# A change to a kernel

A Trainium2 kernel in raw Bass. Each change is traced through the code before it is run; then its result is given, and at the end why.

## The inputs

From the reference program:

~~~python
D_MODEL = 2048
BATCH = 1
SEQ = 256
DEPTH = 1
RET_HEADS = 8
RET_DK = 128
RET_DV = 256
RET_CHUNK = 128
ROPE_BASE = 10000.0
SWA_Q_HEADS = 16
SWA_KV_HEADS = 4
SWA_HEAD_DIM = 64
SWA_WINDOW = 128
SWA_BLOCK = 128
D_FF = 5632
CONV_WIDTH = 3
RMS_EPS = 1e-6
RET_QK_W = RET_HEADS * RET_DK
RET_V_W = RET_HEADS * RET_DV
SWA_Q_W = SWA_Q_HEADS * SWA_HEAD_DIM
SWA_KV_W = SWA_KV_HEADS * SWA_HEAD_DIM
IN_WIDTHS = (RET_QK_W, RET_QK_W, RET_V_W, RET_V_W, SWA_Q_W, SWA_KV_W, SWA_KV_W, D_MODEL, D_MODEL)
IN_WIDTH = sum(IN_WIDTHS)
IN_SPLITS = tuple(int(s) for s in np.cumsum(IN_WIDTHS)[:-1])
kernel_name = "hybrid_retention_swa_sink_convffn"
_drawn_inputs = setup_inputs
def setup_inputs(seed: int = 0) -> dict:
    key = jax.random.key(seed)
    ks = jax.random.split(key, 16)
    f = jnp.float32
    L = DEPTH
    def nrm(k, shape, scale):
        return jax.random.normal(k, shape, f) * scale
    return {
        "x": jax.random.normal(ks[0], (BATCH, SEQ, D_MODEL), f),
        "g_pre_mix": 1.0 + nrm(ks[1], (L, D_MODEL), 0.02),
        "w_in": nrm(ks[2], (L, D_MODEL, IN_WIDTH), D_MODEL ** -0.5),
        "w_ret_o": nrm(ks[3], (L, RET_V_W, D_MODEL), RET_V_W ** -0.5),
        "w_swa_o": nrm(ks[4], (L, SWA_Q_W, D_MODEL), SWA_Q_W ** -0.5),
        "w_out": nrm(ks[5], (L, D_MODEL, D_MODEL), D_MODEL ** -0.5),
        "swa_sinks": nrm(ks[6], (L, SWA_Q_HEADS), 0.5),
        "g_post_mix": 1.0 + nrm(ks[7], (L, D_MODEL), 0.02),
        "g_pre_ffn": 1.0 + nrm(ks[8], (L, D_MODEL), 0.02),
        "w_up": nrm(ks[9], (L, D_MODEL, 2 * D_FF), D_MODEL ** -0.5),
        "conv_w": nrm(ks[10], (L, CONV_WIDTH, 2 * D_FF), CONV_WIDTH ** -0.5),
        "conv_b": nrm(ks[11], (L, 2 * D_FF), 0.01),
        "w_down": nrm(ks[12], (L, D_FF, D_MODEL), D_FF ** -0.5),
        "g_post_ffn": 1.0 + nrm(ks[13], (L, D_MODEL), 0.02),
    }
def setup_inputs(seed=0):
    import zlib
    import numpy as np
    out = dict(_drawn_inputs(seed))
    spreads = {}
    factors = {'swa_sinks': 5.094,
     'g_post_mix': 3.433,
     'g_pre_ffn': 3.452,
     'conv_b': 6.883,
     'g_post_ffn': 4.806}
    for name, (base, spread) in spreads.items():
        noise = np.random.default_rng([zlib.crc32(name.encode()), seed]).standard_normal(out[name].shape)
        drawn = base * np.exp(spread * noise) if base else spread * noise
        out[name] = __import__('jax').numpy.asarray(drawn.astype(out[name].dtype))
    for name, factor in factors.items():
        out[name] = (out[name] * factor).astype(out[name].dtype)
    return out
~~~

## The kernel

This version passes the check below. Parts that the changes do not touch are left out, as marked.

~~~python
from contextlib import ExitStack
import numpy as np
import concourse.bass as bass
from concourse import mybir
ALU = mybir.AluOpType
ACT = mybir.ActivationFunctionType
AX = mybir.AxisListType
F32 = mybir.dt.float32
F32R = mybir.dt.float32r
I32 = mybir.dt.int32
P = 128
D_MODEL = 2048
SEQ = 256
TT = SEQ // P
KT = D_MODEL // P
RET_HEADS, RET_DK, RET_DV = 8, 128, 256
SWA_HEADS, SWA_KV, SWA_DH, WINDOW = 16, 4, 64, 128
D_FF = 5632
EPS = 1e-6
NB = 512
CHUNK = 2048
HALF = CHUNK // 2
RAW_SLOTS = 4
HALF_SLOTS = 4
SK_AT = 0
SV_AT = SK_AT + SWA_KV * SWA_DH
RQ_AT = SV_AT + SWA_KV * SWA_DH
RK_AT = RQ_AT + RET_HEADS * RET_DK
RV_AT = RK_AT + RET_HEADS * RET_DK
SQ_AT = RV_AT + RET_HEADS * RET_DV
RG_AT = SQ_AT + SWA_HEADS * SWA_DH
GR_AT = RG_AT + RET_HEADS * RET_DV
GS_AT = GR_AT + D_MODEL
PROJ_W = GS_AT + D_MODEL
PROJ_BLOCKS = PROJ_W // NB
G_MERGE = PROJ_BLOCKS
G_OUT = G_MERGE + 6
G_UP = G_OUT + 4
UP_GROUPS = D_FF // 256
G_DOWN = G_UP + UP_GROUPS
DOWN_GROUPS = D_FF // (4 * P)
GROUPS = G_DOWN + DOWN_GROUPS
H_MERGE, H_OUT, H_UP, H_DOWN = (8 * g for g in (G_MERGE, G_OUT, G_UP, G_DOWN))
FF_TILES = D_FF // P
FILL_H = 0
FILL_SWA = FILL_H + KT // 2
FILL_RET = FILL_SWA + 4
FILL_MIX = FILL_RET + KT // 2
FILL_H2 = FILL_MIX + KT // 2
VECTOR_PIECES = ((0, 0, 1024), (1, 0, 512), (1, 512, 512), (1, 1536, 512), (1, 1024, 256))
POOL_PIECES = ((0, 1024, 512), (0, 1536, 512), (1, 1280, 256))
MASKED = -3.0e38
RSQRT_MAGIC = float(0x5F3759DF - (3 << 23) - (1 << 31))
def fill_bank(f):
    return 4 + f % 4
def build(nc, weights, x, ident_g_pre, g_ffn, g_post_mix, g_post_ffn, sinks, conv, decay, rope, band, out):
    with ExitStack() as ctx:
        base = (nc.sbuf_base + 31) // 32 * 32
        def place(name, shape, dt, at):
            return nc.alloc_sbuf_tensor_at(name, shape, dt, offset=base + at)
        def sem(name):
            return ctx.enter_context(nc.semaphore(name))
        RAW_AT = 0
        HI_AT = RAW_AT + RAW_SLOTS * CHUNK * 4
        LO_AT = HI_AT + HALF_SLOTS * HALF * 4
        XT_AT = LO_AT + HALF_SLOTS * HALF * 4
        NAT0_AT = XT_AT + KT * 2 * SEQ * 4
        NAT1_AT = NAT0_AT + PROJ_W * 4
        X_AT = NAT1_AT + PROJ_W * 4
        SMALL_AT = X_AT + TT * D_MODEL * 4
# ... lines 71 to 73 left out
        xt = place("xt", [P, KT, 2, SEQ], F32R, XT_AT)
        nat = place("nat", [P, TT, PROJ_W], F32, NAT0_AT)
        x_in = place("x_in", [P, TT, D_MODEL], F32, X_AT)
        decay_sb = place("decay_sb", [P, RET_HEADS, 2 * P], F32, X_AT)
        rope_sb = place("rope_sb", [P, 2, 2, TT, 64], F32, X_AT + 8192)
        qk_rot = place("qk_rot", [P, 2, TT, P], F32, X_AT + 10240)
        swa_qk = place("swa_qk", [P, 2, TT, P], F32, X_AT + 12288)
        swa_qk_t = place("swa_qk_t", [P, 2, SEQ], F32, X_AT + 14336)
        gs0, gs1 = NAT0_AT + GS_AT * 4, NAT1_AT + GS_AT * 4
        rot_tmp = place("rot_tmp", [P, 4, 2, TT, 64], F32, gs0)
        qk_t = place("qk_t", [P, 2, SEQ], F32, gs0 + 4096)
        ret_s = place("ret_s", [P, 3 * P], F32, gs0 + 6144)
        swa_p = place("swa_p", [P, 2, 3 * P], F32, gs1)
        swa_pt = place("swa_pt", [P, 2, 3 * P], F32, gs1 + 3072)
        band_sb = place("band_sb", [P, 3 * P], F32, gs1 + 6144)
        gate_t = place("gate_t", [P, 2, TT, NB], F32, NAT0_AT + RQ_AT * 4)
        swa_xt = place("swa_xt", [P, 8, 2, SEQ], F32R, X_AT)
        mix_t = place("mix_t", [P, 2, PROJ_W], F32R, NAT0_AT)
        gain_mix = place("gain_mix", [P, D_MODEL], F32, X_AT)
        x2 = place("x2", [P, TT, D_MODEL], F32, X_AT)
        y_t = place("y_t", [P, FF_TILES, SEQ], F32, NAT0_AT)
        y_split = place("y_split", [P, 2, 4, 2, SEQ], F32R, NAT1_AT)
        gain_ffn = place("gain_ffn", [P, D_MODEL], F32, NAT1_AT + 16384)
        up_lo = place("up_lo", [P, 4, SEQ], F32, NAT1_AT + 24576)
        up_pad = place("up_pad", [P, 4, SEQ + 2], F32, NAT1_AT + 28672)
        conv_o = place("conv_o", [P, 4, SEQ], F32, NAT1_AT + 32800)
        gelu_o = place("gelu_o", [P, 2, SEQ], F32, NAT1_AT + 36896)
        x2_rms_b = place("x2_rms_b", [P, 4, SEQ], F32, NAT1_AT + 38944)
        y_out = place("y_out", [P, TT, D_MODEL], F32, NAT1_AT + 24576)
        small = [SMALL_AT]
        def tile(name, shape):
            at, size = small[0], 4 * int(np.prod(shape[1:]))
            small[0] += (size + 31) // 32 * 32
            return place(name, shape, F32, at)
# ... lines 108 to 114 left out
        x_rms = tile("x_rms", [P, TT])
# ... lines 116 to 126 left out
        tot_ss = tile("tot_ss", [P, TT])
        out_rms = tile("out_rms", [P, TT])
# ... lines 129 to 134 left out
        ps = ctx.enter_context(nc.psum_tensor("ps", [P, 8, NB], F32))
# ... lines 136 to 139 left out
        x_again_landed = sem("x_again_landed")
# ... lines 141 to 148 left out
        fill_lo = sem("fill_lo")
# ... lines 150 to 152 left out
        x_rms_ready = sem("x_rms_ready")
# ... lines 154 to 168 left out
        swa_pt_done = sem("swa_pt_done")
        swa_pt_copied = sem("swa_pt_copied")
        swa_av_done = sem("swa_av_done")
        swa_out = sem("swa_out")
        gate_tanh = sem("gate_tanh")
        ret_gated = sem("ret_gated")
        swa_gate_tanh = sem("swa_gate_tanh")
        swa_merged = sem("swa_merged")
        mixed_ready = sem("mixed_ready")
        last_half_tile0 = sem("last_half_tile0")
        out_squared = sem("out_squared")
        x2_ready = sem("x2_ready")
        x2_squared = sem("x2_squared")
        diag_ready = sem("diag_ready")
        rms_spread = sem("rms_spread")
        rms_copied = sem("rms_copied")
        up_scaled = sem("up_scaled")
        up_low = sem("up_low")
        up_free = sem("up_free")
        tap0 = sem("tap0")
        taps = sem("taps")
        gelu = sem("gelu")
        y_ready = sem("y_ready")
        y_hi = sem("y_hi")
        y_lo = sem("y_lo")
        down_squared = sem("down_squared")
        out_scaled = sem("out_scaled")
        out_rms_ready = sem("out_rms_ready")
        piece_scaled = sem("piece_scaled")
        pool_result = sem("pool_result")
# ... lines 199 to 201 left out
        def pair(f):
            return ps[:, fill_bank(f), :].rearrange("p (q t) -> p q t", q=2)
        def mix_view(kt, n, part):
            at = (kt % 8) * 2 * SEQ
            v = mix_t[:, kt // 8, at:at + n * 2 * SEQ].rearrange("p (q l t) -> p q l t", q=n, l=2)
            return v[:, :, part, :]
        def fill_target(f, part):
            if FILL_MIX <= f < FILL_H2:
                return mix_view((f - FILL_MIX) * 2, 2, part)
            target, start = ((xt, FILL_H) if f < FILL_SWA else (swa_xt, FILL_SWA) if f < FILL_RET
                             else (xt, FILL_RET) if f < FILL_MIX else (xt, FILL_H2))
            b = (f - start) * 2
            return target[:, b:b + 2, part, :]
        block = ctx.enter_context(nc.Block())
        @block.sync
        def _(sp):
            xv = x.rearrange("(t p) n -> p t n", p=P)
            wv = weights.rearrange("(g j) p n -> g j p n", j=RAW_SLOTS)
            for k in range(8):
                cols, part = slice(2 * P * k, 2 * P * (k + 1)), slice(k % 2 * HALF, (k % 2 + 1) * HALF)
                sp.dma_start(x_in[:, :, cols], xv[:, :, cols]).then_inc(x_landed[k], 16)
                sp.dma_start(raw[:, k // 2, part], wv[0, k // 2][:, part]).then_inc(first_landed[k], 16)
            with sp.Fori(1, GROUPS) as g:
                for j in range(RAW_SLOTS):
# ... lines 226 to 229 left out
            for n, (t, c, n_cols) in enumerate(VECTOR_PIECES):
                cols = slice(c, c + n_cols)
                sp.wait_ge(result, n + 1)
                sp.dma_start(ov[:, t, cols], y_out[:, t, cols]).then_inc(stored, 16)
            sp.wait_ge(stored, 16 * len(VECTOR_PIECES))
            sp.wait_ge(pool_stored, 16 * len(POOL_PIECES))
        @block.gpsimd
        def _(pool):
            for k, (dst, src) in enumerate(((g_ffn_sb, g_ffn), (sinks_sb, sinks), (conv_sb, conv))):
                pool.dma_start(dst[:], src).then_inc(small_landed[k + 1], 16)
            pool.wait_ge(fill_done, FILL_H + KT // 2)
            pool.wait_ge(x_rms_ready, 1)
            for k, (dst, src) in enumerate(((decay_sb, decay), (rope_sb, rope), (band_sb, band))):
                pool.dma_start(dst[:], src).then_inc(tables_landed[k], 16)
# ... lines 244 to 247 left out
            def rotate(s):
                lo = qk[:, :, :, bass.ds(RET_DK * s, 64)]
                hi = qk[:, :, :, bass.ds(RET_DK * s + 64, 64)]
                for n, (half, table) in enumerate(((lo, 0), (hi, 1), (lo, 1), (hi, 0))):
                    last = pool.tensor_tensor(rot_tmp[:, n], half, rope_sb[:, table], ALU.mult)
                last.then_inc(pool_order, 1)
                pool.wait_ge(pool_order, s + 1)
                pool.tensor_tensor(qk_rot[:, :, :, 0:64], rot_tmp[:, 0], rot_tmp[:, 1], ALU.subtract)
                pool.tensor_tensor(qk_rot[:, :, :, 64:128], rot_tmp[:, 2], rot_tmp[:, 3], ALU.add)\
                    .then_inc(qk_rotated, 1)
            def stage(s, kv, with_k):
                last = pool.tensor_copy(swa_qk[:, 0], nat[:, :, bass.ds(SQ_AT + P * s, P)])
                for a in range(2 * with_k):
                    last = pool.tensor_copy(swa_qk[:, 1, :, 64 * a:64 * a + 64],
                                            nat[:, :, bass.ds(SK_AT + SWA_DH * kv, SWA_DH)])
                last.then_inc(swa_staged, 1)
            def heads(i, first):
                for u in range(2):
                    s = 2 * i + u
                    if not (first and u == 0):
                        pool.wait_ge(ret_t_done, s)
                        pool.wait_ge(qk_rotated, s)
                    rotate(s)
                    if first:
                        pool.wait_ge(z_free, 11 + u)
                    if not (first and u == 0):
                        pool.wait_ge(swa_t_done, s)
                    stage(s, i, u == 0)
            heads(0, True)
            with pool.Fori(1, 4) as i:
                heads(i, False)
            pool.wait_ge(ret_gated, 4)
            pool.dma_start(nat[:, :, RG_AT:GR_AT], x.rearrange("(t p) n -> p t n", p=P))\
                .then_inc(x_again_landed, 16)
            pool.wait_ge(weights_used, H_OUT)
            pool.dma_start(gain_mix[:], g_post_mix).then_inc(gain_mix_landed, 16)
            pool.wait_ge(fill_done, FILL_H2 + 8)
            pool.dma_start(gain_ffn[:], g_post_ffn).then_inc(gain_ffn_landed, 16)
            pool.wait_ge(rms_copied, 1)
            def scale_group():
                pool.tensor_tensor(up_pad[:, :, 2:SEQ + 2], up_lo[:], x2_rms_b[:], ALU.mult)\
                    .then_inc(up_scaled, 1)
            pool.wait_ge(up_free, 2)
            scale_group()
            with pool.Fori(1, UP_GROUPS) as i:
                pool.wait_ge(up_free, i + 2)
                pool.wait_ge(taps, i)
                scale_group()
            for n, (t, c, n_cols) in enumerate(POOL_PIECES):
                cols = slice(c, c + n_cols)
                pool.wait_ge(piece_scaled, n + 1)
                pool.tensor_tensor(y_out[:, t, cols], y_out[:, t, cols], x2[:, t, cols], ALU.add)\
                    .then_inc(pool_result, 1)
        @block.scalar
        def _(act):
            def split_hi(g, k):
                if isinstance(g, int) and g == 0:
                    act.wait_ge(first_landed[k], 16)
                elif k % 2 == 0:
                    act.wait_ge(raw_landed[k // 2], 16 * g)
                if not (isinstance(g, int) and 8 * g + k < HALF_SLOTS):
                    act.wait_ge(weights_used, 8 * g + k - (HALF_SLOTS - 1))
                nc.scalar.activation(w_hi[:, k % HALF_SLOTS, :],
                                     raw[:, k // 2, (k % 2) * HALF:(k % 2 + 1) * HALF],
                                     ACT.Copy).then_inc(hi_ready, 1)
            def high(f, scale=1.0, gain=None):
                act.wait_ge(fill_done, f + 1)
                if gain is None:
                    nc.scalar.activation(fill_target(f, 0), pair(f), ACT.Copy, scale=scale)\
                        .then_inc(fill_hi, 1)
                    return
                kt = 2 * (f % 8) if f < FILL_H2 else 2 * (f - FILL_H2)
                for q in range(2):
                    last = nc.scalar.activation(fill_target(f, 0)[:, q, :], pair(f)[:, q, :], ACT.Copy,
                                                scale=gain[:, kt + q:kt + q + 1])
                last.then_inc(fill_hi, 1)
            def evict(m, bank):
                act.wait_ge(weights_used, 8 * m + 8)
                for t in range(TT):
                    last = nc.scalar.activation(nat[:, t, bass.ds(NB * m, NB)], ps[:, bank + t, :],
                                                ACT.Copy, scale=x_rms[:, t:t + 1])
                last.then_inc(z_free, 1)
            act.dma_start(ident_g_pre_sb[:], ident_g_pre).then_inc(small_landed[0], 16)
            act.wait_ge(ones_ready, 1)
            nc.scalar.activation(swa_m[:], ones[:, 0:4], ACT.Copy).then_inc(z_free, 1)
            act.wait_ge(small_landed[0], 16)
            for k in range(8):
# ... lines 335 to 343 left out
            with act.Fori(0, 5) as i:
                for u in range(2):
                    for k in range(8):
                        split_hi(2 * i + 1 + u, k)
                        if k == 3:
                            act.wait_ge(x_rms_ready, 1)
                            evict(2 * i + u, 2 * u)
            with act.Fori(0, 4) as i:
                for u in range(2):
                    s = 2 * i + u
                    for k in range(8):
                        split_hi(2 * i + 11 + u, k)
                        if k == 3:
                            evict(2 * i + 10 + u, 2 * u)
                            act.wait_ge(ret_t_done, s + 1)
                            nc.scalar.activation(qk_t[:], ps[:, 4, :].rearrange("p (w t) -> p w t", w=2),
                                                 ACT.Copy).then_inc(ret_t_copied, 1)
                            act.wait_ge(swa_t_done, s + 1)
                            new = SEQ * (2 - u)
                            nc.scalar.activation(swa_qk_t[:].rearrange("p w t -> p (w t)")[:, 0:new],
                                                 ps[:, 5, 0:new], ACT.Copy).then_inc(swa_t_copied, 1)
                        if k == 4:
                            act.wait_ge(swa_max, s + 1)
# ... lines 367 to 373 left out
                        if k == 6:
# ... lines 375 to 378 left out
                            nc.scalar.activation(nat[:, :, bass.ds(RV_AT + RET_DV * s, RET_DV)],
                                                 ps[:, 4, :].rearrange("p (t v) -> p t v", t=TT),
                                                 ACT.Copy).then_inc(ret_out, 1)
                        if k == 7:
                            act.wait_ge(swa_pt_done, s + 1)
# ... lines 384 to 386 left out
            for j in range(4):
                for k in range(8):
# ... lines 389 to 392 left out
                    if k == 4:
                        act.wait_ge(z_free, j + 17)
                        nc.scalar.activation(gate_t[:, j % 2], nat[:, :, RG_AT + NB * j:RG_AT + NB * (j + 1)],
                                             ACT.Tanh, scale=0.5).then_inc(gate_tanh, 1)
                    if k == 5:
                        gr = nat[:, :, GR_AT + NB * j:GR_AT + NB * (j + 1)]
                        nc.scalar.activation(gr, gr, ACT.Tanh, scale=0.5)
            for n in range(4):
                for k in range(12):
# ... lines 402 to 411 left out
                    if k == 6:
                        act.wait_ge(z_free, PROJ_BLOCKS + 1)
                        gs = nat[:, :, GS_AT + NB * n:GS_AT + NB * (n + 1)]
                        nc.scalar.activation(gs, gs, ACT.Tanh, scale=0.5).then_inc(swa_gate_tanh, 1)
            def squares(t, nb, bank):
                nc.scalar.activation(nat[:, t, GR_AT + NB * nb:GR_AT + NB * (nb + 1)], ps[:, bank + t, :],
                                     ACT.Square, accum_out=out_ss[:, t, nb:nb + 1]).then_inc(out_squared, 1)
            for p_ in range(2):
                for k in range(16):
                    split_hi(G_OUT + 2 * p_ + k // 8, k % 8)
                    if p_ == 0 and k in (5, 6):
                        high(FILL_MIX + 6 + k - 5, scale=0.5)
                    if p_ == 1 and k == 3:
                        act.wait_ge(weights_used, H_OUT + 16)
                        for nb, bank in ((0, 2), (1, 4)):
                            for t in range(TT):
                                squares(t, nb, bank)
            for k in range(2):
                split_hi(G_UP, k)
            act.wait_ge(weights_used, H_UP - 2)
            for t in range(TT):
                squares(t, 2, 0)
            split_hi(G_UP, 2)
            act.wait_ge(last_half_tile0, 1)
            squares(0, 3, 2)
            act.wait_ge(weights_used, H_UP)
            squares(1, 3, 2)
            split_hi(G_UP, 3)
            act.wait_ge(small_landed[1], 16)
            for k in range(8):
                high(FILL_H2 + k, gain=g_ffn_sb)
                if k in (5, 7):
                    split_hi(G_UP, 4 + k // 7)
            act.wait_ge(x2_ready, 4 * TT)
            for t in range(TT):
                nc.scalar.activation(nat[:, t, GS_AT:PROJ_W], x2[:, t, :], ACT.Square,
                                     accum_out=x2_ss[:, t:t + 1]).then_inc(x2_squared, 1)
            for k in (6, 7):
                split_hi(G_UP, k)
            def up_tile(i, f):
                return 2 * i + f if f < 2 else FF_TILES + 2 * i + f - 2
            def up_group_out(i, k, bank):
                if k == 3:
                    act.wait_ge(weights_used, H_UP + 8 * i + 8)
                    nc.scalar.activation(up_lo[:], ps[:, bank:bank + 4, SEQ:2 * SEQ], ACT.Copy)\
                        .then_inc(up_low, 1)
                if k == 6:
                    act.wait_ge(up_scaled, i + 1)
                    for f in range(4):
                        c = conv_sb[:, bass.ds(up_tile(i, f), 1), :]
                        last = nc.scalar.activation(conv_o[:, f, :], up_pad[:, f, 0:SEQ], ACT.Identity,
                                                    scale=c[:, 0, 0:1], bias=c[:, 0, 3:4])
                    last.then_inc(tap0, 1)
                if k == 7:
# ... lines 466 to 483 left out
            def stage_hi(i, par):
                nc.scalar.activation(y_split[:, par, :, 0, :], y_t[:, bass.ds(4 * i, 4), :], ACT.Copy)\
                    .then_inc(y_hi, 1)
# ... lines 487 to 500 left out
            for i in (9, 10):
                for k in range(8):
                    split_hi(G_DOWN + i, k)
                    if k == 4 and i == 9:
                        stage_hi(10, 0)
            for nb in range(4):
                for t in range(TT):
                    if nb == 3 and t == 0:
                        act.wait_ge(last_half_tile0, 2)
                    else:
                        act.wait_ge(weights_used, H_DOWN + 80 + 2 * nb + 2)
                    nc.scalar.activation(raw[:, nb, t * NB:(t + 1) * NB], ps[:, 2 * nb + t, :], ACT.Square,
                                         accum_out=down_ss[:, t, nb:nb + 1]).then_inc(down_squared, 1)
            act.wait_ge(out_rms_ready, 1)
            for t, c, n_cols in POOL_PIECES:
                cols = slice(c, c + n_cols)
                nc.scalar.activation(y_out[:, t, cols], y_out[:, t, cols], ACT.Copy,
                                     scale=out_rms[:, t:t + 1]).then_inc(piece_scaled, 1)
            for n, (t, c, n_cols) in enumerate(POOL_PIECES):
                cols = slice(c, c + n_cols)
                act.wait_ge(pool_result, n + 1)
                act.dma_start(out.rearrange("(t p) n -> p t n", p=P)[:, t, cols], y_out[:, t, cols])\
                    .then_inc(pool_stored, 16)
        @block.vector
        def _(dve):
            chain = [0]
            def link(ins):
                ins.then_inc(order, 1)
                chain[0] = chain[0] + 1
                dve.wait_ge(order, chain[0])
            def split_lo(g, k):
                dve.wait_ge(hi_ready, 8 * g + k + 1)
                nc.vector.tensor_tensor(w_lo[:, k % HALF_SLOTS, :],
                                        raw[:, k // 2, (k % 2) * HALF:(k % 2 + 1) * HALF],
                                        w_hi[:, k % HALF_SLOTS, :].bitcast(F32), ALU.subtract)\
                    .then_inc(lo_ready, 1)
            def low(f, scale=1.0, gain=None):
                dve.wait_ge(fill_hi, f + 1)
                hi = fill_target(f, 0).bitcast(F32)
                if gain is None:
                    nc.vector.scalar_tensor_tensor(out=fill_target(f, 1), in0=pair(f), scalar=scale, in1=hi,
                                                   op0=ALU.mult, op1=ALU.subtract).then_inc(fill_lo, 1)
                    return
                kt = 2 * (f % 8) if f < FILL_H2 else 2 * (f - FILL_H2)
                for q in range(2):
                    last = nc.vector.scalar_tensor_tensor(
                        out=fill_target(f, 1)[:, q, :], in0=pair(f)[:, q, :],
                        scalar=gain[:, kt + q:kt + q + 1], in1=hi[:, q, :],
                        op0=ALU.mult, op1=ALU.subtract)
                last.then_inc(fill_lo, 1)
            def rsqrt(y, ss, n, width, signal=None):
                v, t = rs_v[:, 0:n], rs_t[:, 0:n]
                link(nc.vector.tensor_scalar(v, ss, 1.0 / width, EPS, ALU.mult, ALU.add))
                link(nc.vector.tensor_scalar(y.bitcast(I32), v.bitcast(I32), -0.5, RSQRT_MAGIC,
                                             ALU.mult, ALU.add))
                for n_, scale in enumerate((64.0, 16.0, 4.0)):
                    link(nc.vector.scalar_tensor_tensor(out=t, in0=y, scalar=scale, in1=y,
                                                        op0=ALU.mult, op1=ALU.mult))
                    link(nc.vector.tensor_tensor(t, t, v, ALU.mult))
                    last = nc.vector.scalar_tensor_tensor(out=y, in0=t, scalar=-3.0, in1=y,
                                                          op0=ALU.add, op1=ALU.mult)
                    if n_ < 2 or signal is None:
                        link(last)
                    else:
                        last.then_inc(signal, 1)
                        dve.wait_ge(signal, 1)
            nc.vector.memset(ones[:], 1.0).then_inc(ones_ready, 1)
            dve.wait_ge(small_landed[0], 16)
            for k in range(8):
                if k >= 2:
                    split_lo(0, k)
                low(FILL_H + k, gain=g_pre_sb)
                if k < 2:
                    split_lo(0, k)
                cols = slice(2 * P * k, 2 * P * (k + 1))
                last = nc.vector.tensor_tensor_reduce(
                    out=nat[:, 0, GS_AT:PROJ_W][:, cols], in0=x_in[:, 0, cols], in1=x_in[:, 0, cols],
                    scale=1.0, scalar=0.0, op0=ALU.mult, op1=ALU.add, accum_out=x_ss[:, 0, k:k + 1])
            link(last)
            for k in range(8):
                split_lo(1, k)
                if k == 1:
                    dve.wait_ge(x_squared, 1)
                    link(nc.vector.tensor_reduce(tot_ss[:], x_ss[:], AX.X, ALU.add))
                    rsqrt(x_rms[:], tot_ss[:], TT, D_MODEL, signal=x_rms_ready)
            with dve.Fori(2, 11) as g:
                for k in range(8):
                    split_lo(g, k)
            dve.wait_ge(tables_landed[0], 16)
            dve.wait_ge(tables_landed[2], 16)
            dve.wait_ge(small_landed[2], 16)
            LINKS = 5
            start = chain[0]
            with dve.Fori(0, 4) as i:
                for u in range(2):
                    s = 2 * i + u
                    chain[0] = 2 * LINKS * i + (start + LINKS * u)
                    for k in range(8):
                        split_lo(2 * i + 11 + u, k)
                        if k == 3:
                            dve.wait_ge(ret_s_done, s + 1)
                            nc.vector.tensor_tensor(ret_s[:, 0:2 * P].rearrange("p (a n) -> p a n", a=1),
                                                    ps[:, 6:7, 0:2 * P],
                                                    decay_sb[:, bass.ds(s, 1), :], ALU.mult)
                            nc.vector.tensor_tensor(ret_s[:, 2 * P:3 * P].rearrange("p (a n) -> p a n", a=1),
                                                    ps[:, 6:7, 2 * P:3 * P],
# ... lines 607 to 658 left out
            def gates(n):
                return (nat[:, :, GR_AT + NB * n:GR_AT + NB * (n + 1)],
                        nat[:, :, GS_AT + NB * n:GS_AT + NB * (n + 1)])
            def merge_swa(n):
                dve.wait_ge(weights_used, H_MERGE + 12 * n + 4)
                dve.wait_ge(swa_gate_tanh, n + 1)
                gs = gates(n)[1]
                nc.vector.scalar_tensor_tensor(out=gs, in0=gs, scalar=1.0, in1=ps[:, 2:4, :],
                                               op0=ALU.add, op1=ALU.mult).then_inc(swa_merged, 1)
            def merge_ret(n):
                dve.wait_ge(weights_used, H_MERGE + 12 * n + 12)
                gr, gs = gates(n)
                link(nc.vector.scalar_tensor_tensor(out=gr, in0=gr, scalar=1.0, in1=ps[:, 0:2, :],
                                                    op0=ALU.add, op1=ALU.mult))
                nc.vector.tensor_tensor(gr, gr, gs, ALU.add).then_inc(mixed_ready, 1)
            for n in range(4):
                for k in range(12):
# ... lines 676 to 687 left out
            def scale_out(t, nb, bank):
                dve.wait_ge(out_squared, 2 * nb + t + 1)
                return nc.vector.tensor_tensor(nat[:, t, GS_AT + NB * nb:GS_AT + NB * (nb + 1)],
                                               ps[:, bank + t, :], gain_mix[:, NB * nb:NB * (nb + 1)],
                                               ALU.mult)
            for p_ in range(2):
                for k in range(16):
                    split_lo(G_OUT + 2 * p_ + k // 8, k % 8)
                    if p_ == 0:
                        if k == 3:
                            merge_ret(3)
                        if k in (5, 6):
                            low(FILL_MIX + 6 + k - 5, scale=0.5)
                    elif k == 3:
                        dve.wait_ge(gain_mix_landed, 16)
                        for nb, bank in ((0, 2), (1, 4)):
                            for t in range(TT):
                                scale_out(t, nb, bank).then_inc(out_scaled, 1)
            for k in range(2):
                split_lo(G_UP, k)
            for t in range(TT):
                scale_out(t, 2, 0)
            split_lo(G_UP, 2)
            link(scale_out(0, 3, 2))
            dve.wait_ge(out_squared, 4 * TT)
            link(nc.vector.tensor_reduce(tot_ss[:], out_ss[:], AX.X, ALU.add))
            rsqrt(out_rms[:], tot_ss[:], TT, D_MODEL)
            dve.wait_ge(x_again_landed, 16)
            def residual(c):
                cols = slice(c * NB, (c + 1) * NB)
                for t in range(TT):
                    nc.vector.scalar_tensor_tensor(out=x2[:, t, cols], in0=nat[:, t, GS_AT:PROJ_W][:, cols],
                                                   scalar=out_rms[:, t:t + 1],
                                                   in1=nat[:, t, RG_AT:GR_AT][:, cols],
                                                   op0=ALU.mult, op1=ALU.add).then_inc(x2_ready, 1)
            residual(0)
            for c in range(4):
                if c < 3:
                    residual(c + 1)
                low(FILL_H2 + 2 * c, gain=g_ffn_sb)
                low(FILL_H2 + 2 * c + 1, gain=g_ffn_sb)
                if c == 1:
                    link(scale_out(1, 3, 2))
                if c > 0:
                    split_lo(G_UP, 2 + c)
            nc.vector.memset(up_pad[:, :, 0:2], 0.0).then_inc(up_free, 1)
            dve.wait_ge(x2_squared, 2)
            rsqrt(x2_rms[:], x2_ss[:], TT, D_MODEL)
            for t in range(TT):
                last = nc.vector.tensor_scalar(diag[:, t, :], ident_sb, x2_rms[:, t:t + 1], None, ALU.mult)
            last.then_inc(diag_ready, 1)
            for k in (6, 7):
                split_lo(G_UP, k)
            def up_tile(i, f):
                return 2 * i + f if f < 2 else FF_TILES + 2 * i + f - 2
            UP_LINKS = 1
            def up_group_out(i, k, bank):
                if k == 3:
                    dve.wait_ge(up_low, i + 1)
                    nc.vector.tensor_tensor(up_lo[:], ps[:, bank:bank + 4, 0:SEQ], up_lo[:],
                                            ALU.add).then_inc(up_free, 1)
                if k == 6:
                    dve.wait_ge(tap0, i + 1)
# ... lines 751 to 759 left out
                if k == 7:
                    dve.wait_ge(gelu, i + 1)
                    nc.vector.tensor_tensor(y_t[:, bass.ds(2 * i, 2), :], conv_o[:, 0:2, :], gelu_o[:],
                                            ALU.mult).then_inc(y_ready, 1)
            start = chain[0]
            for k in range(8):
# ... lines 766 to 774 left out
            def stage_lo(i, par):
                dve.wait_ge(y_hi, i + 1)
                nc.vector.tensor_tensor(y_split[:, par, :, 1, :], y_t[:, bass.ds(4 * i, 4), :],
                                        y_split[:, par, :, 0, :].bitcast(F32), ALU.subtract)\
                    .then_inc(y_lo, 1)
# ... lines 780 to 790 left out
            for i in (9, 10):
                for k in range(8):
                    split_lo(G_DOWN + i, k)
                    if k == 4 and i == 9:
                        stage_lo(10, 0)
            def scale_down(t, nb):
                dve.wait_ge(down_squared, 2 * nb + t + 1)
                return nc.vector.tensor_tensor(y_out[:, t, nb * NB:(nb + 1) * NB], ps[:, 2 * nb + t, :],
                                               gain_ffn[:, nb * NB:(nb + 1) * NB], ALU.mult)
            dve.wait_ge(gain_ffn_landed, 16)
            for nb in range(4):
                for t in range(TT):
                    if (nb, t) != (3, 1):
                        last = scale_down(t, nb)
            link(last)
            dve.wait_ge(down_squared, 4 * TT)
            link(nc.vector.tensor_reduce(tot_ss[:], down_ss[:], AX.X, ALU.add))
            rsqrt(out_rms[:], tot_ss[:], TT, D_MODEL, signal=out_rms_ready)
            link(scale_down(1, 3))
            for t, c, n_cols in VECTOR_PIECES:
                cols = slice(c, c + n_cols)
                nc.vector.scalar_tensor_tensor(out=y_out[:, t, cols], in0=y_out[:, t, cols],
                                               scalar=out_rms[:, t:t + 1], in1=x2[:, t, cols],
                                               op0=ALU.mult, op1=ALU.add).then_inc(result, 1)
        @block.tensor
        def _(pe):
            mm = nc.tensor.matmul
            def products(h, k, left, bank, first, last, wait=None, early=None):
                if wait is not None:
                    pe.wait_ge(*wait)
                pe.wait_ge(lo_ready, h + 1)
                hi, lo = w_hi[:, k % HALF_SLOTS, :], w_lo[:, k % HALF_SLOTS, :]
                for t in range(TT):
                    o = ps[:, bank + t, :]
                    for q in range(2):
                        cols = slice(q * NB, (q + 1) * NB)
                        mm(o, left(q, 0, t), hi[:, cols], start=first and q == 0, stop=False,
                           skip_group_check=True)
                        mm(o, left(q, 0, t), lo[:, cols], start=False, stop=False, skip_group_check=True)
                        ins = mm(o, left(q, 1, t), hi[:, cols], start=False, stop=last and q == 1,
                                 skip_group_check=True)
                    if early is not None and t == 0:
                        ins.then_inc(early, 1)
                ins.then_inc(weights_used, 1)
            def from_xt(kt0):
                return lambda q, part, t: xt[:, kt0 + q, part, t * P:(t + 1) * P]
            def fill(f, source):
                if f >= 4:
                    pe.wait_ge(fill_lo, f - 3)
                for q in range(2):
                    for t in range(TT):
                        o = ps[:, fill_bank(f), q * SEQ + t * P:q * SEQ + (t + 1) * P]
                        ins = nc.tensor.transpose(o, source(q, t), ident_sb)
                ins.then_inc(fill_done, 1)
            def fill_x(b):
                pe.wait_ge(x_landed[b], 16)
                fill(FILL_H + b, lambda q, t: x_in[:, t, (2 * b + q) * P:(2 * b + q + 1) * P])
            def keep_warm(n):
                for _ in range(n):
                    mm(ps[:, 7, 0:P], ones[:], ones[:], start=True, stop=True)
# ... lines 851 to 869 left out
            for k in range(8):
# ... lines 871 to 874 left out
                else:
                    products(k, k, from_xt(2 * k), 0, False, k == 7, wait=(fill_lo, k + 1))
            def projection(m, k, bank):
                wait = (z_free, m) if k == 0 else None
                products(8 * m + k, k, from_xt(2 * k), bank, k == 0, k == 7, wait=wait)
# ... lines 880 to 909 left out
            def retention_out(s):
                pe.wait_ge(ret_masked, s + 1)
                v = [nat[:, t, bass.ds(RV_AT + RET_DV * s, RET_DV)] for t in range(TT)]
                mm(ps[:, 4, 0:RET_DV], ret_s[:, 0:P], v[0], start=True, stop=True)
                mm(ps[:, 4, RET_DV:], ret_s[:, P:2 * P], v[0], start=True, stop=False)
                mm(ps[:, 4, RET_DV:], ret_s[:, 2 * P:3 * P], v[1], start=False, stop=True)\
                    .then_inc(ret_av_done, 1)
            def window_transposes(s):
                pe.wait_ge(swa_exp, s + 1)
                for a in range(2):
                    for j in range(3):
                        cols = slice(j * P, (j + 1) * P)
                        ins = nc.tensor.transpose(ps[:, 7 - 2 * a, cols], swa_p[:, a, cols], ident_sb)
                ins.then_inc(swa_pt_done, 1)
            def window_out(s, kv):
                pe.wait_ge(swa_pt_copied, s + 1)
                v = [nat[:, t, bass.ds(SV_AT + SWA_DH * kv, SWA_DH)] for t in range(TT)]
                for a in range(2):
                    o = [ps[:, 6, SWA_DH * (2 * a + t):SWA_DH * (2 * a + t + 1)] for t in range(TT)]
                    mm(o[0], swa_pt[:, a, 0:P], v[0], start=True, stop=True)
                    mm(o[1], swa_pt[:, a, P:2 * P], v[0], start=True, stop=False)
                    ins = mm(o[1], swa_pt[:, a, 2 * P:3 * P], v[1], start=False, stop=True)
                ins.then_inc(swa_av_done, 1)
# ... lines 933 to 947 left out
            def fill_heads(f):
                at = RV_AT + (f - FILL_RET) * 2 * P if f >= FILL_RET else SQ_AT + (f - FILL_SWA) * 2 * P
                fill(f, lambda q, t: nat[:, t, at + q * P:at + (q + 1) * P])
# ... lines 951 to 956 left out
            def fill_mix(f):
                at = GR_AT + (f - FILL_MIX) * 2 * P
                pe.wait_ge(mixed_ready, (f - FILL_MIX) // 2 + 1)
                fill(f, lambda q, t: nat[:, t, at + q * P:at + (q + 1) * P])
            pe.wait_ge(ret_gated, 4)
            for n in range(4):
                for k in range(12):
# ... lines 964 to 973 left out
                    if k < 4:
                        products(h, k, lambda q, part, t: swa_xt[:, 2 * k + q, part, t * P:(t + 1) * P],
                                 2, k == 0, k == 3, wait=(fill_lo, FILL_SWA + k + 1) if n == 0 else None)
                    else:
                        products(h, k, from_xt(2 * (k - 4)), 0, k == 4, k == 11,
                                 wait=(fill_lo, FILL_RET + k - 4 + 1) if n == 0 else None)
            for p_, banks in enumerate(((2, 4), (0, 2))):
                for k in range(16):
                    group, b, e = k // 4, k // 2 % 2, k % 2
                    kt0 = 4 * group + 2 * e
                    if p_ == 0 and k in (2, 3):
                        fill_mix(FILL_MIX + 6 + k - 2)
                    if k == 0:
                        pe.wait_ge(*((swa_merged, 4) if p_ == 0 else (mixed_ready, 4)))
                    if k == 2:
                        pe.wait_ge(*((fill_lo, FILL_MIX + 6) if p_ == 0 else (out_scaled, TT)))
                    products(H_OUT + 16 * p_ + k, k,
                             lambda q, part, t: mix_view(kt0 + q, 1, part)[:, 0, t * P:(t + 1) * P],
                             banks[b], group == 0 and e == 0, group == 3 and e == 1,
                             wait=(fill_lo, FILL_MIX + kt0 // 2 + 1) if p_ == 0 else None,
                             early=last_half_tile0 if p_ == 1 and k == 15 else None)
            def up_half(i, k, bank):
                if k == 0 and not (isinstance(i, int) and i == 0):
                    pe.wait_ge(up_free, i)
                pe.wait_ge(lo_ready, 8 * i + (H_UP + k + 1))
                hi, lo = w_hi[:, k % HALF_SLOTS, :], w_lo[:, k % HALF_SLOTS, :]
                kt0 = k % 4 * 4
                for q in range(4):
                    kt = kt0 + q
                    for f in range(2):
                        o = ps[:, bank + 2 * (k // 4) + f, :]
                        cols = slice(q * 2 * P + f * P, q * 2 * P + (f + 1) * P)
                        mm(o, hi[:, cols], xt[:, kt, :, :].rearrange("p l t -> p (l t)"),
                           start=kt == 0, stop=False, skip_group_check=True)
                        ins = mm(o[:, 0:SEQ], lo[:, cols], xt[:, kt, 0, :],
                                 start=False, stop=kt == KT - 1, skip_group_check=True)
                ins.then_inc(weights_used, 1)
            def fill_h2(b):
                pe.wait_ge(x2_ready, 2 * (b // 2) + 2)
                fill(FILL_H2 + b, lambda q, t: x2[:, t, (2 * b + q) * P:(2 * b + q + 1) * P])
            keep_warm(12)
            for b in range(4):
                fill_h2(b)
            for k in range(8):
                if k in (1, 2):
                    fill_h2(2 * k + 2)
                    fill_h2(2 * k + 3)
                if k < 4:
                    pe.wait_ge(fill_lo, FILL_H2 + 2 * k + 2)
                up_half(0, k, 0)
            for k in range(8):
                if k == 2:
                    pe.wait_ge(diag_ready, 1)
                    for n in range(2):
                        for t in range(TT):
                            at = n * SEQ + t * P
                            ins = mm(ps[:, 6, at:at + P], ones[:], diag[:, t, :], start=True, stop=True)
                    ins.then_inc(rms_spread, 1)
                if k == 4:
                    pe.wait_ge(rms_copied, 1)
                up_half(1, k, 4)
# ... lines 1035 to 1038 left out
            def down(i, par, first, last):
                for k in range(8):
                    if k == 0:
                        pe.wait_ge(y_lo, i + 1)
                    if first and k in (0, 4):
                        pe.wait_ge(up_free, UP_GROUPS + k // 4)
                    e = k % 2
                    products(8 * i + (H_DOWN + k), k,
                             lambda q, part, t: y_split[:, par, 2 * e + q, part, t * P:(t + 1) * P],
                             2 * (k // 2), first and e == 0, last and e == 1,
                             early=last_half_tile0 if last and k == 7 else None)
# ... lines 1050 to 1068 left out
    before = np.where(k > q, 0.0, MASKED)
    band = np.concatenate([same, before, same], axis=1).astype(np.float32)
    return np.eye(P, dtype=np.float32), decay, rope, band
def _weight_stream(w_in, w_ret_o, w_swa_o, w_out, w_up, w_down):
    def blocks(w):
        k, n = w.shape
        return w.reshape(k // (4 * P), 4, P, n // NB, NB).transpose(3, 0, 2, 1, 4)
# ... lines 1076 to 1085 left out
def kernel(x, g_pre_mix, w_in, w_ret_o, w_swa_o, w_out, swa_sinks, g_post_mix,
# ... lines 1087 to 1105 left out
    args = {k: nc.dram_tensor(k, v.shape, mybir.dt.from_np(v.dtype), kind="ExternalInput").ap()
            for k, v in arrays.items()}
    out = nc.dram_tensor("out", (SEQ, D_MODEL), F32, kind="ExternalOutput").ap()
# ... lines 1109 to 1112 left out
~~~

## The check

Each version is built for the chip and then run in the instruction-level simulator with its race detector on. The run must end, and the outputs must be finite and agree with the reference within bounds. A version can fail by a data race, a semaphore race, a deadlock, NaN or inf, wrong values, a read of memory that it has not written, or a refusal by the build. The simulator fills memory that was never written with NaN and refuses most reads of bytes that still belong to an earlier tile. The race detector takes semaphore waits and drains, with what follows from them, as order. Queue order serves between TensorE's matmuls and transposes, except in the row-tile case below; on another engine it does not order a compute instruction's write after an earlier compute instruction's read, whatever the distance. It also counts as data races, when nothing orders them, two engines on one PSUM bank and 32-partition quadrant, reads included; two matmuls from different row tiles of one tiling mode into one bank and quadrant; and two Pool instructions in which different Q7 cores both read or both write the same 16 partitions, the cores being counted from each operand's start partition. A wait on an engine's compute instruction covers its earlier compute instructions. Most reads of SBUF or PSUM bytes last written under another tensor's name are refused, padding included.

## Change 1, to the kernel above

~~~diff
--- before.py
+++ after.py
@@ -47,8 +47,10 @@
 FILL_RET = FILL_SWA + 4
 FILL_MIX = FILL_RET + KT // 2
 FILL_H2 = FILL_MIX + KT // 2
-VECTOR_PIECES = ((0, 0, 1024), (1, 0, 512), (1, 512, 512), (1, 1536, 512), (1, 1024, 256))
-POOL_PIECES = ((0, 1024, 512), (0, 1536, 512), (1, 1280, 256))
+VECTOR_PIECES = ((0, 0, 256), (0, 256, 512), (0, 768, 512), (1, 0, 512), (1, 1536, 512), (1, 512, 512))
+POOL_PIECES = ((0, 1280, 256), (0, 1536, 512), (1, 1024, 512))
+VECTOR_X2 = ((0, 0), (1, 0), (0, 1), (1, 1), (1, 3))
+POOL_X2 = ((0, 2), (1, 2), (0, 3))
 MASKED = -3.0e38
 RSQRT_MAGIC = float(0x5F3759DF - (3 << 23) - (1 << 31))
 def fill_bank(f):
@@ -178,6 +180,8 @@
         last_half_tile0 = sem("last_half_tile0")
         out_squared = sem("out_squared")
         x2_ready = sem("x2_ready")
+        x2_scaled = sem("x2_scaled")
+        x2_pool_ready = sem("x2_pool_ready")
         x2_squared = sem("x2_squared")
         diag_ready = sem("diag_ready")
         rms_spread = sem("rms_spread")
@@ -281,6 +285,12 @@
                 .then_inc(x_again_landed, 16)
             pool.wait_ge(weights_used, H_OUT)
             pool.dma_start(gain_mix[:], g_post_mix).then_inc(gain_mix_landed, 16)
+            pool.wait_ge(x_again_landed, 16)
+            for n, (t, c) in enumerate(POOL_X2):
+                cols = slice(c * NB, (c + 1) * NB)
+                pool.wait_ge(x2_scaled, n + 1)
+                pool.tensor_tensor(x2[:, t, cols], nat[:, t, GS_AT:PROJ_W][:, cols],
+                                   nat[:, t, RG_AT:GR_AT][:, cols], ALU.add).then_inc(x2_pool_ready, 1)
             pool.wait_ge(fill_done, FILL_H2 + 8)
             pool.dma_start(gain_ffn[:], g_post_ffn).then_inc(gain_ffn_landed, 16)
             pool.wait_ge(rms_copied, 1)
@@ -437,12 +447,17 @@
             act.wait_ge(weights_used, H_UP)
             squares(1, 3, 2)
             split_hi(G_UP, 3)
+            act.wait_ge(out_rms_ready, 1)
+            for t, c in POOL_X2:
+                part = nat[:, t, GS_AT + NB * c:GS_AT + NB * (c + 1)]
+                nc.scalar.activation(part, part, ACT.Copy, scale=out_rms[:, t:t + 1]).then_inc(x2_scaled, 1)
             act.wait_ge(small_landed[1], 16)
             for k in range(8):
                 high(FILL_H2 + k, gain=g_ffn_sb)
                 if k in (5, 7):
                     split_hi(G_UP, 4 + k // 7)
-            act.wait_ge(x2_ready, 4 * TT)
+            act.wait_ge(x2_ready, len(VECTOR_X2))
+            act.wait_ge(x2_pool_ready, len(POOL_X2))
             for t in range(TT):
                 nc.scalar.activation(nat[:, t, GS_AT:PROJ_W], x2[:, t, :], ACT.Square,
                                      accum_out=x2_ss[:, t:t + 1]).then_inc(x2_squared, 1)
@@ -511,7 +526,7 @@
                         act.wait_ge(weights_used, H_DOWN + 80 + 2 * nb + 2)
                     nc.scalar.activation(raw[:, nb, t * NB:(t + 1) * NB], ps[:, 2 * nb + t, :], ACT.Square,
                                          accum_out=down_ss[:, t, nb:nb + 1]).then_inc(down_squared, 1)
-            act.wait_ge(out_rms_ready, 1)
+            act.wait_ge(out_rms_ready, 2)
             for t, c, n_cols in POOL_PIECES:
                 cols = slice(c, c + n_cols)
                 nc.scalar.activation(y_out[:, t, cols], y_out[:, t, cols], ACT.Copy,
@@ -562,8 +577,8 @@
                     if n_ < 2 or signal is None:
                         link(last)
                     else:
-                        last.then_inc(signal, 1)
-                        dve.wait_ge(signal, 1)
+                        last.then_inc(signal[0], 1)
+                        dve.wait_ge(*signal)
             nc.vector.memset(ones[:], 1.0).then_inc(ones_ready, 1)
             dve.wait_ge(small_landed[0], 16)
             for k in range(8):
@@ -582,7 +597,7 @@
                 if k == 1:
                     dve.wait_ge(x_squared, 1)
                     link(nc.vector.tensor_reduce(tot_ss[:], x_ss[:], AX.X, ALU.add))
-                    rsqrt(x_rms[:], tot_ss[:], TT, D_MODEL, signal=x_rms_ready)
+                    rsqrt(x_rms[:], tot_ss[:], TT, D_MODEL, signal=(x_rms_ready, 1))
             with dve.Fori(2, 11) as g:
                 for k in range(8):
                     split_lo(g, k)
@@ -711,23 +726,22 @@
             link(scale_out(0, 3, 2))
             dve.wait_ge(out_squared, 4 * TT)
             link(nc.vector.tensor_reduce(tot_ss[:], out_ss[:], AX.X, ALU.add))
-            rsqrt(out_rms[:], tot_ss[:], TT, D_MODEL)
+            rsqrt(out_rms[:], tot_ss[:], TT, D_MODEL, signal=(out_rms_ready, 1))
             dve.wait_ge(x_again_landed, 16)
-            def residual(c):
+            def residual(t, c):
                 cols = slice(c * NB, (c + 1) * NB)
-                for t in range(TT):
-                    nc.vector.scalar_tensor_tensor(out=x2[:, t, cols], in0=nat[:, t, GS_AT:PROJ_W][:, cols],
-                                                   scalar=out_rms[:, t:t + 1],
-                                                   in1=nat[:, t, RG_AT:GR_AT][:, cols],
-                                                   op0=ALU.mult, op1=ALU.add).then_inc(x2_ready, 1)
-            residual(0)
+                nc.vector.scalar_tensor_tensor(out=x2[:, t, cols], in0=nat[:, t, GS_AT:PROJ_W][:, cols],
+                                               scalar=out_rms[:, t:t + 1],
+                                               in1=nat[:, t, RG_AT:GR_AT][:, cols],
+                                               op0=ALU.mult, op1=ALU.add).then_inc(x2_ready, 1)
+            for t, c in VECTOR_X2[:4]:
+                residual(t, c)
             for c in range(4):
-                if c < 3:
-                    residual(c + 1)
                 low(FILL_H2 + 2 * c, gain=g_ffn_sb)
                 low(FILL_H2 + 2 * c + 1, gain=g_ffn_sb)
                 if c == 1:
                     link(scale_out(1, 3, 2))
+                    residual(*VECTOR_X2[4])
                 if c > 0:
                     split_lo(G_UP, 2 + c)
             nc.vector.memset(up_pad[:, :, 0:2], 0.0).then_inc(up_free, 1)
@@ -805,10 +819,11 @@
             link(last)
             dve.wait_ge(down_squared, 4 * TT)
             link(nc.vector.tensor_reduce(tot_ss[:], down_ss[:], AX.X, ALU.add))
-            rsqrt(out_rms[:], tot_ss[:], TT, D_MODEL, signal=out_rms_ready)
-            link(scale_down(1, 3))
-            for t, c, n_cols in VECTOR_PIECES:
+            rsqrt(out_rms[:], tot_ss[:], TT, D_MODEL, signal=(out_rms_ready, 2))
+            for n, (t, c, n_cols) in enumerate(VECTOR_PIECES):
                 cols = slice(c, c + n_cols)
+                if n == 3:
+                    link(scale_down(1, 3))
                 nc.vector.scalar_tensor_tensor(out=y_out[:, t, cols], in0=y_out[:, t, cols],
                                                scalar=out_rms[:, t:t + 1], in1=x2[:, t, cols],
                                                op0=ALU.mult, op1=ALU.add).then_inc(result, 1)
@@ -1000,6 +1015,8 @@
                 kt0 = k % 4 * 4
                 for q in range(4):
                     kt = kt0 + q
+                    if isinstance(i, int) and i == 0 and k < 4 and q % 2 == 0:
+                        pe.wait_ge(fill_lo, FILL_H2 + kt // 2 + 1)
                     for f in range(2):
                         o = ps[:, bank + 2 * (k // 4) + f, :]
                         cols = slice(q * 2 * P + f * P, q * 2 * P + (f + 1) * P)
@@ -1009,17 +1026,17 @@
                                  start=False, stop=kt == KT - 1, skip_group_check=True)
                 ins.then_inc(weights_used, 1)
             def fill_h2(b):
-                pe.wait_ge(x2_ready, 2 * (b // 2) + 2)
+                pe.wait_ge(x2_ready, (2, 4, 4, 5)[b // 2])
+                if b >= 4:
+                    pe.wait_ge(x2_pool_ready, (2, 3)[b // 2 - 2])
                 fill(FILL_H2 + b, lambda q, t: x2[:, t, (2 * b + q) * P:(2 * b + q + 1) * P])
-            keep_warm(12)
+            keep_warm(20)
             for b in range(4):
                 fill_h2(b)
             for k in range(8):
                 if k in (1, 2):
                     fill_h2(2 * k + 2)
                     fill_h2(2 * k + 3)
-                if k < 4:
-                    pe.wait_ge(fill_lo, FILL_H2 + 2 * k + 2)
                 up_half(0, k, 0)
             for k in range(8):
                 if k == 2:
~~~

### Trace

1. The diff, hunk by hunk.
- Constants: `VECTOR_PIECES` becomes 6 pieces and `POOL_PIECES` stays at 3. `VECTOR_X2` (5 blocks) and `POOL_X2` (3 blocks) are new.
- Semaphores `x2_scaled` and `x2_pool_ready` are added.
- Pool: three adds into `x2` from the GS and RG columns of `nat`, after `x_again_landed`.
- Scalar: after `split_hi(G_UP, 3)`, three in-place scalings of GS columns by `out_rms`. The wait before the squares of `x2` is split in two, and the tail wait becomes `out_rms_ready` 2.
- Vector: `signal` is now a (semaphore, value) pair. The first out-norm signals `out_rms_ready` 1. `residual(t, c)` writes one block: four before the loop, the fifth at c == 1. At the tail, `scale_down(1, 3)` moves to n == 3.
- Tensor: per-q `fill_lo` waits in `up_half(0, ...)`, new waits in `fill_h2`, and `keep_warm(20)`.

2. Coverage. `x2` has 2 × 4 blocks. Vector does (0,0), (1,0), (0,1), (1,1), (1,3), and Pool does (0,2), (1,2), (0,3). That makes all eight, each once. For the output, row tile 0 has vector columns 0-1280 and Pool 1280-2048. Row tile 1 has vector 0-512, 1536-2048 and 512-1024, and Pool 1024-1536. Complete.

3. The signal values. `rsqrt` ends with `last.then_inc(signal[0], 1)` and `dve.wait_ge(*signal)`. `x_rms_ready` goes to 1, `out_rms_ready` to 1 and later 2. Scalar waits for 1, then for 2. The second increment comes after the vector wait on `down_squared` 8, which Scalar increments after its own wait for 1, so no increment can stand in for another. That chain also orders Scalar's first reads of `out_rms` before the second norm rewrites it.

4. Do Scalar's new inputs exist? It scales `nat[:, t, GS_AT + NB * c:...]` for (0,2), (1,2), (0,3). Vector wrote these in `scale_out(t, 2, 0)` and `link(scale_out(0, 3, 2))`, all before the norm that increments `out_rms_ready`. Closed by `act.wait_ge(out_rms_ready, 1)`.

5. Do Pool's inputs exist? GS is covered by `pool.wait_ge(x2_scaled, n + 1)`, RG by `pool.wait_ge(x_again_landed, 16)`. All operands are in SBUF, so Pool may touch them. Each of the three adds reads and writes disjoint columns, and partition p is served by the same Q7 core in each.

6. Which bytes does Pool write? `x2` is placed at `X_AT`, shape [P, 2, 2048] fp32. Block (t, c) lies at `X_AT` + 8192·t + 2048·c. But `gain_mix` is also at `X_AT`, 8192 bytes long, exactly under `x2[:, 0, :]`. So:
- (0,2) covers bytes 4096-6144, that is `gain_mix[:, 1024:1536]`.
- (1,2) lies beyond `gain_mix`.
- (0,3) covers bytes 6144-8192, that is `gain_mix[:, 1536:2048]`.
Question: are all reads of those gain columns finished?

7. Gain columns for nb = 2 are read by `scale_out(0, 2, 0)` and `scale_out(1, 2, 0)`, both before the norm. Pool's (0,2) follows `out_rms_ready` through Scalar and `x2_scaled`. Ordered. The vector blocks (0,0) and (0,1) overwrite columns read by scale_outs ahead of `link(scale_out(0, 3, 2))`, so they are ordered too.

8. Gain columns for nb = 3 are read twice. `scale_out(0, 3, 2)` precedes the norm. `scale_out(1, 3, 2)` reads `gain_mix[:, NB * nb:NB * (nb + 1)]` with nb = 3, and stands at `if c == 1: link(scale_out(1, 3, 2))`, after the norm, after four residuals and after `low(FILL_H2 + 0..3)`. Before the change the overwriting block was `residual(3)`, issued at c = 2 after that link; the link supplied the order.

9. What now holds Pool's (0,3) behind that read? Pool waits for `x2_scaled` 3. Scalar increments it right after `out_rms_ready` 1, before any `high(FILL_H2 + k)`. Vector increments `out_rms_ready` before `scale_out(1, 3, 2)`. Pool's other waits (`weights_used` H_OUT, `x_again_landed`) are earlier still. No path leads from `scale_out(1, 3, 2)` to Pool's write, nor from Pool's write back to it: `low(FILL_H2 + 3)` needs `fill_hi`, then `fill_done` for f = FILL_H2 + 3, then `x2_ready` 4, which are vector increments only. `x2_pool_ready` first appears in `fill_h2(4)`. The two accesses are unordered on the same bytes, one a write.

10. Likely timing. Scalar's three scalings of 512 take about 0.6-0.7 µs each; Pool's two-input adds run at about 2.5 cycles per element by the Trainium skill, so near 1.1 µs each. Pool could reach (0,3) about 3-4 µs after the norm. Vector does four fp32 residuals at 1×, about 0.7 µs each, plus four `low` calls behind PE fills. Pool probably overwrites the gain first, and then the read would use residual values, or be refused as bytes last written as `x2`. The missing order does not depend on which comes first.

11. Remaining places. The fifth residual (1,3) follows the linked scale_out, so its GS input is complete. Squares of `x2` write GS after `x2_ready` 5 and `x2_pool_ready` 3, so all readers are done.

12. Deadlock question. `fill_h2(6)` needs `x2_ready` 5, which needs vector to pass `low(FILL_H2 + 3)`; that fill is issued earlier on PE. `up_half(0, 0)` needs `fill_lo` FILL_H2 + 1 and + 2 and already staged weights. `up_half(0, 1)` needs + 3 and + 4. No cycle appears.

13. Tail: pieces n = 0..2 do not touch (1, 1536:2048), and `link(scale_down(1, 3))` precedes n = 3, where (1,0) is followed by (1,1536). Pool's pieces do not need it. Ordered.

14. Weighing. One fault stands: Pool's `x2[:, 0, 1536:2048]` write against vector's read of `gain_mix[:, 1536:2048]` in `scale_out(1, 3, 2)`. It is unordered on every schedule. The refusal of stale-named bytes is a consequence on the likely schedule, so the forecast is a data race, with the refused read second.

Verdict before the run: it fails with a data race (chance of passing: 4 in 100).

### Result

The version read memory that it had not written, or went out of bounds.

~~~text
RuntimeError: Attempt to read data for sbuf tensor gain_mix_69 (id: 26) accessed memory that's potentially conflicting with
  - x2_70 (line 62, 
~~~

## Trying a fix

Step 9 found it: `gain_mix_69` is the table read by `scale_out(1, 3, 2)`, `x2_70` Pool's (0, 3) block over it. The message is cut after "line 62,". Pool's third add needs a count that follows that read; `x2_ready` 5 does, through `link` and the fifth residual.

~~~diff
--- before.py
+++ after.py
@@ -290,4 +290,6 @@
                 cols = slice(c * NB, (c + 1) * NB)
                 pool.wait_ge(x2_scaled, n + 1)
+                if n == 2:
+                    pool.wait_ge(x2_ready, len(VECTOR_X2))
                 pool.tensor_tensor(x2[:, t, cols], nat[:, t, GS_AT:PROJ_W][:, cols],
                                    nat[:, t, RG_AT:GR_AT][:, cols], ALU.add).then_inc(x2_pool_ready, 1)
~~~

The fifth `x2_ready` increment comes only after `link(scale_out(1, 3, 2))`, so Pool's overwrite follows the gain read. The new risk is a deadlock, but `low(FILL_H2 + 0..3)` needs only fills that wait for `x2_ready` 2 and 4, and `fill_h2(4)` needs Pool's first two blocks alone. The count ends at 5 and has one incrementing engine. A second hidden fault at the tail or in left-out lines remains possible; none is visible in the printed waits, so passing is likely. Chance of passing: 91 in 100.

The patched version passed the check.

The added wait puts the third Pool add after the gain read, and the passing run bears that out; no chip ran it. The patch cures the fault. It gives up that add's overlap with the deferred read and, beyond the need, with the fifth residual, which reads none of its bytes. The forecast's "`fill_h2(4)` needs Pool's first two blocks alone" holds for the blocks it reads; its waits also include `x2_ready` 4 and, inside `fill`, `fill_lo`, and neither depends on Pool's third add.

## Why change 1 failed

The rule is the check's: most reads of bytes last written under another tensor's name are refused, this one included. Before the change, vector itself wrote those columns, behind the link after the last gain read. A chip (not run) could be harmed too: the Trainium skill's architecture overview says engines synchronize only through semaphores, and a Pool write landing first would make row tile 1 use residual values as gain.

The trace in hindsight. Steps 6, 8 and 9 reached the cause; step 14 put the wrong symptom first and the refused read second. It said "The refusal of stale-named bytes is a consequence on the likely schedule, so the forecast is a data race", assuming without evidence that the race would be reported before the read was refused.

Step 9 also stopped short. It found no edge between the write and the read, but did not conclude that Pool's release always precedes the read: `low(FILL_H2 + 3)` waits for `fill_hi`, and Scalar's `high` calls stand behind all three `x2_scaled` increments. At that point vector still needs eight `high` activations of 256 columns, about 0.5 µs each by the skill's figures, while Pool owes at most about two adds of 1.1 µs. That made a finished Pool write, and a refused read, the likely event. Step 10's timing agreed with this, and step 14 did not follow it.

Step 12's finding that the fill behind `low(FILL_H2 + 3)` is issued on PE before `fill_h2(6)` holds. As that fill does not wait for Pool's third add either, the patched version can wait for `x2_ready` 5 without a cycle.

To carry over. When blocks of an overwriting tensor move to another engine, map each block to the bytes of the tensor beneath it and find the semaphore path from every late read of those bytes to the new writer. If the write probably lands first, expect a refused stale read under a checker that tracks names.
